# A change to a kernel

A Trainium2 kernel in raw Bass. Each change is traced through the code before it is run; then its result is given, and at the end why.

## The inputs

From the reference program:

~~~python
D_MODEL = 1024
BATCH = 1
SEQ = 256
DEPTH = 2
CTX_LEN = 256
GRID_W = 64
N_HEADS = 8
N_KV_HEADS = 2
HEAD_DIM = 64
ATTN_W = N_HEADS * HEAD_DIM
KV_W = N_KV_HEADS * HEAD_DIM
CONV_W = D_MODEL - ATTN_W
MIX_W = ATTN_W + CONV_W
IN_W = ATTN_W + 2 * KV_W + 2 * CONV_W
CONV_K = 31
D_FF = 2816
N_EXPERTS = 8
TOP_K = 2
Q_BLOCK = 128
ROPE_THETA = 10000.0
EPS = 1e-6
kernel_name = "hybrid_attn_conformer_moe_prefix_dit"
_drawn_inputs = setup_inputs
def setup_inputs(seed: int = 0) -> dict:
    key = jax.random.key(seed)
    ks = jax.random.split(key, 32)
    f32 = jnp.float32
    n_dense = (DEPTH + 1) // 2
    n_moe = DEPTH // 2
    def nrm(k, shape, scale):
        return jax.random.normal(k, shape, f32) * scale
    return dict(
        x=nrm(ks[0], (BATCH, SEQ, D_MODEL), 1.0),
        c=nrm(ks[1], (BATCH, D_MODEL), 1.0),
        ctx=nrm(ks[2], (BATCH, CTX_LEN, D_MODEL), 1.0),
        c_ctx=nrm(ks[3], (D_MODEL,), 1.0),
        w_ada=nrm(ks[4], (DEPTH, D_MODEL, 6 * D_MODEL), D_MODEL ** -0.5),
        b_ada=nrm(ks[5], (DEPTH, 6 * D_MODEL), 0.01),
        norm1_g=1.0 + nrm(ks[6], (DEPTH, D_MODEL), 0.01),
        w_in=nrm(ks[7], (DEPTH, D_MODEL, IN_W), D_MODEL ** -0.5),
        q_norm_g=1.0 + nrm(ks[8], (DEPTH, HEAD_DIM), 0.01),
        k_norm_g=1.0 + nrm(ks[9], (DEPTH, HEAD_DIM), 0.01),
        dw_w=nrm(ks[10], (DEPTH, CONV_K, CONV_W), CONV_K ** -0.5),
        dw_b=nrm(ks[11], (DEPTH, CONV_W), 0.01),
        conv_ln_g=1.0 + nrm(ks[12], (DEPTH, CONV_W), 0.01),
        conv_ln_b=nrm(ks[13], (DEPTH, CONV_W), 0.01),
        w_out=nrm(ks[14], (DEPTH, MIX_W, D_MODEL), MIX_W ** -0.5),
        norm2_g=1.0 + nrm(ks[15], (DEPTH, D_MODEL), 0.01),
        ffn_w1=nrm(ks[16], (n_dense, D_MODEL, D_FF), D_MODEL ** -0.5),
        ffn_w3=nrm(ks[17], (n_dense, D_MODEL, D_FF), D_MODEL ** -0.5),
        ffn_w2=nrm(ks[18], (n_dense, D_FF, D_MODEL), D_FF ** -0.5),
        router_w=nrm(ks[19], (n_moe, D_MODEL, N_EXPERTS), D_MODEL ** -0.5),
        router_b=nrm(ks[20], (n_moe, N_EXPERTS), 0.01),
        exp_w1=nrm(ks[21], (n_moe, N_EXPERTS, D_MODEL, D_FF), D_MODEL ** -0.5),
        exp_w3=nrm(ks[22], (n_moe, N_EXPERTS, D_MODEL, D_FF), D_MODEL ** -0.5),
        exp_w2=nrm(ks[23], (n_moe, N_EXPERTS, D_FF, D_MODEL), D_FF ** -0.5),
        final_g=1.0 + nrm(ks[24], (D_MODEL,), 0.01),
    )
def setup_inputs(seed=0):
    import zlib
    import numpy as np
    out = dict(_drawn_inputs(seed))
    spreads = {}
    factors = {'norm1_g': 8.0,
     'q_norm_g': 8.0,
     'k_norm_g': 8.0,
     'dw_b': 8.0,
     'conv_ln_g': 4.259,
     'conv_ln_b': 5.171,
     'router_b': 30.343,
     'final_g': 32.361,
     'norm2_g': 3.202}
    for name, (base, spread) in spreads.items():
        noise = np.random.default_rng([zlib.crc32(name.encode()), seed]).standard_normal(out[name].shape)
        drawn = base * np.exp(spread * noise) if base else spread * noise
        out[name] = __import__('jax').numpy.asarray(drawn.astype(out[name].dtype))
    for name, factor in factors.items():
        out[name] = (out[name] * factor).astype(out[name].dtype)
    return out
~~~

## The kernel

This version passes the check below. Parts that the changes do not touch are left out, as marked.

~~~python
from contextlib import ExitStack
import concourse.bass as bass
from concourse import mybir
ALU = mybir.AluOpType
ACT = mybir.ActivationFunctionType
F32 = mybir.dt.float32
F32R = mybir.dt.float32r
AX = mybir.AxisListType.X
P = 128
D = 1024
KT = D // P
S = 256
TT = 2 * S
HD = 64
NQ = 512
NC = 4
INW = 1792
TAPS = 31
PAD = TAPS // 2
FF = 2816
NF = FF // P
# ... lines 22 to 26 left out
SLOTS = 5
SLOT = 2 * 3 * D
OFF = [s * SLOT for s in range(SLOTS)]
TAIL = OFF[4] + SLOT
# ... lines 31 to 36 stand in the diff
CH = 6
TILES = [4, 4, 4, 4, 4, 2]
NG = NE * CH
# ... lines 40 to 66 left out
def backbone(nc, t, out):
    with ExitStack() as ctx:
# ... lines 69 to 74 left out
        ring = sb("weight_ring", RING)
# ... lines 76 to 84 left out
        scr = sb("scratch", 8192)
# ... lines 86 to 88 left out
        vec2 = sb("vec2", 56)
        dwt = sb("conv_weights", 248)
        rows = scr[:, 0:4 * P]
        qk_g = sb("qk_gain", 4)
        mod = sb("modulation", 2 * 96)
        gain = sb("norm_gain", 4 * 16)
        silu_c = sb("silu_c", 2 * KT + 32)
# ... lines 96 to 105 left out
        bank = [ctx.enter_context(nc.psum_tensor(f"bank{i}", [P, 512], F32)) for i in range(8)]
        xv = xT[:, :].rearrange("p (c t) -> p c t", c=KT)
        hv = hT[:, :].rearrange("p (c t) -> p c t", c=KT)
        xtok = hT[:, :].rearrange("p (n d) -> p n d", n=4)
        def const(name):
            i = CONSTS.index(name) * P
            return con[:, i:i + P]
        ident = const("ident")
# ... lines 114 to 117 left out
        ypad = scr[:, 3584:3584 + 8 * (S + 2 * PAD)].rearrange("p (c s t) -> p c s t", c=NC, s=2)
        o = 3584 + 8 * (S + 2 * PAD)
        tmpA = [scr[:, o:o + 512], scr[:, o + 512:o + 1024]]
        diag = [scr[:, o + 1024:o + 1152], scr[:, o + 1152:o + 1280]]
        rstd = scr[:, o + 1280:o + 1792]
        assert o + 1792 + 4 * P <= 8192
        acc = [ring[:, TAIL + i * 512:TAIL + (i + 1) * 512] for i in range(NC)]
        tmpB = [ring[:, TAIL + 2048 + i * 512:TAIL + 2560 + i * 512] for i in range(2)]
# ... lines 126 to 147 left out
        frstd = scr[:, 4096:4096 + S]
        otok = xT[:, :].rearrange("p (n d) -> p n d", n=4)
        mods = [mod[:, l * 96:(l + 1) * 96].rearrange("p (m v) -> p m v", v=2) for l in range(2)]
# ... lines 151 to 157 stand in the diff
                 "qk_mm", "qk_sq", "qk_raw", "qk_stat", "qk_rstd", "qk_norm", "qk_rot", "roped",
                 "u_mm", "u_sig", "glu",
                 "conv_step", "sc_mm", "nb_ready", "exp_done", "diag_ready", "pt_mm", "pt_ready",
                 "pv_mm", "o_ready", "centred", "ln_sq", "ln_scaled", "mix_ready",
                 "wo_mm", "x1", "sq2", "scaled2", "h2_ready"]
        once = {n: sem(n) for n in ["st1", "st2", "ks_mm", "ks_ready", "v_mm", "v_ready", "conv3", "mean_mm", "var_mm"]}
        L = [{n: sem(f"{n}_{l}") for n in names} | once for l in range(2)]
# ... lines 165 to 167 left out
        f_mm, f_silu, a_ready, y_mm, x2 = sem("f_mm"), sem("f_silu"), sem("a_ready"), sem("y_mm"), sem("x2")
        hi_ready, lo_ready, y_part = sem("hi_ready"), sem("lo_ready"), sem("y_part")
# ... lines 170 to 180 left out
        filled = [sem(f"slot_filled_{s}") for s in range(SLOTS)]
# ... lines 182 to 184 left out
        def k_major(w, a, b):
            return w.rearrange("(k p) n -> p k n", p=P)[:, :, a:b]
        fills, slot_of = [], []
        def slot(n, k, w, at=0, halves=False):
            s = slot_of[n]
            a = at if halves else OFF[s] + at
            return (slot_r[s] if halves else ring)[:, a:a + k * w].rearrange("p (k n) -> p k n", k=k)
        def fill(parts, free, s):
            n = len(fills)
# ... lines 194 to 228 stand in the diff
        freed = []
        last = {}
        for n, (parts, free) in enumerate(fills):
            sl = slot_of[n]
# ... lines 233 to 239 stand in the diff
        def arrived(eng, n):
            eng.wait_ge(filled[slot_of[n]], landed[n])
        stage = slot_r[STAGE]
        h_hi = [stage[:, k * TT:(k + 1) * TT] for k in range(KT)]
        h_lo = [hT_r[:, k * TT:(k + 1) * TT] for k in range(KT)]
        piece_hi = [stage[:, 4096 + i * D:4096 + (i + 1) * D].rearrange("p (k n) -> p k n", k=KT) for i in range(2)]
        f2_hi = [slot_r[0][:, 4096 + i * D:4096 + (i + 1) * D] for i in range(2)]
# ... lines 247 to 249 left out
        def piece(h, halves=False):
            n, half = divmod(h, 2)
# ... lines 252 to 282 left out
        def _(sp):
# ... lines 284 to 307 left out
            def expert_weights(r):
                def first(g):
# ... lines 310 to 336 left out
        def _(pe):
            mm = pe.matmul
# ... lines 339 to 341 left out
            pe.transpose(bank[7][:, 120:176], rows[0:56, P:2 * P], ident[0:56, 0:56])
            pe.transpose(bank[7][:, 176:300], rows[0:124, 2 * P:3 * P], ident[0:124, 0:124])
            pe.transpose(bank[7][:, 300:424], rows[0:124, 3 * P:4 * P], ident[0:124, 0:124]).then_inc(vec_mm, 1)
            pe.wait_ge(x_in, 32)
            for c in range(KT):
                if c >= 2:
                    pe.wait_ge(xt_ready, c - 1)
# ... lines 349 to 373 stand in the diff
                    pe.wait_ge(sq, k + 1)
                    i = mm(bank[4][:, 0:T], const("mean_d"), hv[:, k, 0:T], start=(k == 0), stop=(k == KT - 1))
                i.then_inc(st, 1)
            for l in range(2):
# ... lines 378 to 394 stand in the diff
                    if i_ < 5:
                        j = i_
                        T = TQ if j < 4 else TT
# ... lines 398 to 407 stand in the diff
                        pe.wait_ge(m["qk_sq"], j + 1)
                        if j >= 2:
# ... lines 410 to 415 stand in the diff
                        if j >= 2:
# ... lines 417 to 455 stand in the diff
                        pe.wait_ge(m["exp_done"], u - 1)
                    key = qn[4] if c // 2 == hh else kswap
                    p0 = HD * hh
                    q0 = sg * S + qt * P
                    mm(bank[u % 2][:, 0:TT - k0 * P], qn[c][p0:p0 + HD, q0:q0 + P], key[p0:p0 + HD, k0 * P:TT],
                       start=True, stop=True).then_inc(m["sc_mm"], 1)
                score(0)
                for st in range(len(U) + 2):
                    u = st - 1
                    if 0 <= u < len(U):
# ... lines 466 to 469 left out
                        for kt in range(nk):
                            i = mm(bank[2 + u % 2][:, kt * P:(kt + 1) * P], tmpA[u % 2][:, kt * P:(kt + 1) * P],
                                   diag[u % 2], start=True, stop=True)
# ... lines 473 to 485 stand in the diff
                        kv = c // 2
                        nk = 4 - k0
                        pe.wait_ge(m["pt_ready"], u + 1)
                        ci = u // 4
                        if u % 4 == 0 and ci >= 2:
                            pe.wait_ge(m["o_ready"], ci - 1)
                        for kt in range(nk):
                            i = mm(bank[4 + ci % 2][HD * hh:HD * hh + HD, qt * P:(qt + 1) * P],
# ... lines 494 to 509 stand in the diff
                pe.wait_ge(m["mix_ready"], NC)
                for j in range(KT):
                    arrived(pe, F[l]["wo"][j // 4])
                    w = slot(F[l]["wo"][j // 4], KT, 512)
                    if j >= 4:
                        pe.wait_ge(m["x1"], ns * (j - 3))
# ... lines 516 to 518 left out
                    i.then_inc(m["wo_mm"], 1)
                norm_stats(m["sq2"], m["st2"], TQ)
                pe.wait_ge(m["x1"], ns * KT)
                pe.wait_ge(m["h2_ready"], ns * KT)
# ... lines 523 to 602 left out
            def experts(r):
                def turn(g):
                    pe.wait_ge(a_tok, NG * r + g + 1)
                    for q in range(TILES[g % CH]):
                        i = pe.transpose(bank[6][:, q * C:(q + 1) * C], act_tok[:, q * P:(q + 1) * P], ident)
                    i.then_inc(a_mm, 1)
# ... lines 609 to 687 left out
        def _(act):
# ... lines 689 to 700 left out
            def root(dst, bank_, T, stat, n, done):
                act.wait_ge(stat, n)
                f(dst[:, 0:T], bank_[:, 0:T], ACT.Sqrt, bias=eps[:, 0:1]).then_inc(done, 1)
            act.wait_ge(eps_ready, 1)
# ... lines 705 to 715 stand in the diff
            def shift(m, l, which, done, ready):
                n = 0
                for c in range(KT):
                    for sg in ([0, 1] if which == 0 else segs[l]):
                        act.wait_ge(m[done], n + 1)
                        h = hv[:, c, sg * S:(sg + 1) * S]
                        f(h, h, ACT.Identity, bias=mods[l][:, 24 * which + c, sg:sg + 1]).then_inc(m[ready], 1)
                        n += 1
                    if which == 1 and l == 0:
                        act.wait_ge(m[ready], n)
                        f(h_hi[c], hv[:, c, :], ACT.Copy).then_inc(hi_ready, 1)
            def piece_halves(h):
                if h >= 2:
                    act.wait_ge(f_mm, h - 1)
                if h % 4 == 0:
                    arrived(act, F[0]["w13"][h // 4])
                f(piece_hi[h % 2], piece(h), ACT.Copy).then_inc(hi_ready, 1)
            def second_halves(n):
                if n >= 2:
                    act.wait_ge(y_part, n - 1)
                if n % 2 == 0:
                    arrived(act, F[0]["w2"][n // 2])
                f(f2_hi[n % 2], f2_row(n), ACT.Copy).then_inc(hi_ready, 1)
                act.wait_ge(a_ready, n + 1)
                f(a_hi[n % 2], aT[n], ACT.Copy).then_inc(hi_ready, 1)
            def split_hi(v, end=UNITS):
                if v < end:
# ... lines 743 to 745 left out
                    f(hi_unit(v), raw_unit(v), ACT.Copy).then_inc(unit_hi, 1)
            for l in range(2):
                m = L[l]
                ns = len(segs[l])
                TQ = ns * S
                if l == 0:
                    act.wait_ge(xt_mm, KT)
                    act.wait_ge(xt_ready, KT)
                for c in range(KT):
# ... lines 755 to 768 stand in the diff
                        T = TQ if j < 4 else TT
# ... lines 770 to 775 stand in the diff
                        if j == 0:
                            act.wait_ge(m["scaled1"], 2 * KT)
# ... lines 778 to 808 stand in the diff
                            act.wait_ge(m["pt_mm"], st - 1)
                        n = TT - U[st][3] * P
                        f(tmpA[st % 2][:, 0:n], bank[st % 2][:, 0:n], ACT.Exp, bias=att[:, 32 + st:33 + st],
                          scale=HD ** -0.5, accum_out=att[:, 64 + st:65 + st]).then_inc(m["exp_done"], 1)
                    u = st - 1
                    if 0 <= u < len(U):
                        n = TT - U[u][3] * P
                        act.wait_ge(m["pt_mm"], u + 1)
                        if u >= 2:
                            act.wait_ge(m["pv_mm"], u - 1)
                        f(tmpB[u % 2][:, 0:n], bank[2 + u % 2][:, 0:n], ACT.Copy).then_inc(m["pt_ready"], 1)
                    u = st - 2
                    if 0 <= u < len(U) and u % 4 == 3:
                        c, _, _, _, sg = U[u]
# ... lines 823 to 838 stand in the diff
                else:
                    act.wait_ge(m["mix_ready"], NC)
                    for v in range(3):
                        split_hi(v)
                act.wait_ge(m["wo_mm"], KT)
                for c in range(KT):
                    act.wait_ge(m["x1"], ns * (c + 1))
                    f(hv[:, c, 0:TQ], xv[:, c, 0:TQ], ACT.Square).then_inc(m["sq2"], 1)
                act.wait_ge(m["ln_scaled"], NC)
                root(rstd, bank[4], TQ, m["st2"], l + 1, m["root"])
                shift(m, l, 1, "scaled2", "h2_ready")
                if l == 0:
                    for n in range(NF):
# ... lines 852 to 854 left out
                        act.wait_ge(f_mm, 2 * n + 1)
                        f(aT[n], bank[n % 2][:, :], ACT.Silu).then_inc(f_silu, 1)
# ... lines 857 to 867 left out
            def experts(r):
# ... lines 869 to 885 left out
                def rows_out(e):
# ... lines 887 to 889 left out
                    for d in range(2):
                        f(y_hi[:, d * 512:(d + 1) * 512], bank[4 + d][0:C, :], ACT.Copy,
                          scale=gate_col[:, e % 2:e % 2 + 1]).then_inc(yh_ready, 1)
# ... lines 893 to 930 left out
        def _(dve):
            chain = [0]
            def link(ins):
                chain[0] += 1
                ins.then_inc(dve_chain, 1)
                dve.wait_ge(dve_chain, chain[0])
            ts, tt, stt = dve.tensor_scalar, dve.tensor_tensor, dve.scalar_tensor_tensor
# ... lines 938 to 944 left out
            def scale(m, l, which, src, done, T):
# ... lines 946 to 958 left out
            def piece_rest(h):
                dve.wait_ge(hi_ready, piece_count(h))
                tt(piece(h, True), piece(h), piece_hi[h % 2].bitcast(F32), ALU.subtract).then_inc(lo_ready, 1)
            def second_rest(n):
                dve.wait_ge(hi_ready, second_count(n, 0))
                tt(f2_row(n, True), f2_row(n), f2_hi[n % 2].bitcast(F32), ALU.subtract).then_inc(lo_ready, 1)
                dve.wait_ge(hi_ready, second_count(n, 1))
                tt(a_lo[n], aT[n], a_hi[n % 2].bitcast(F32), ALU.subtract).then_inc(lo_ready, 1)
            def modulation(l, b):
                m = L[l]
                dve.wait_ge(m["mod_t"], b + 1)
                lo = 16 * b
                bias = vec1[:, l * 48 + lo:l * 48 + lo + 16].rearrange("p (m v) -> p m v", v=1).to_broadcast([P, 16, 2])
                ps = bank[7][:, :].rearrange("p (m q) -> p m q", q=32)[:, :, 0:2]
                link(tt(mods[l][:, lo:lo + 16, :], ps, bias, ALU.add))
                which, s0 = {0: (0, 8), 1: (0, 8), 2: (1, 32)}[b]
                g = vec2[:, 16 * which + 8 * l:16 * which + 8 * l + 8]
                g = g.rearrange("p (m v) -> p m v", v=1).to_broadcast([P, KT, 2])
                stt(out=gains[l][which], in0=mods[l][:, s0:s0 + 8, :], scalar=1.0, in1=g,
                    op0=ALU.add, op1=ALU.mult).then_inc(m["mod_done"], 1)
                dve.wait_ge(m["mod_done"], b + 1)
            for l in range(2):
                m = L[l]
                ns = len(segs[l])
# ... lines 983 to 994 stand in the diff
                        j = st
                        T = TQ if j < 4 else TT
                        dve.wait_ge(m["qk_sq"], j + 1)
                        g = qk_g[:, 2 * l + j // 4:2 * l + j // 4 + 1]
                        ts(qn[j][:, 0:T], bank[j % 2][:, 0:T], g, None, ALU.mult).then_inc(m["qk_raw"], 1)
                    j = st - 1
                    if 0 <= j < 5:
                        T = TQ if j < 4 else TT
                        dve.wait_ge(m["root"], j + 2)
                        dve.reciprocal(rstd[:, 0:T], rstd[:, 0:T]).then_inc(m["qk_rstd"], 1)
                        dve.wait_ge(m["qk_rstd"], j + 1)
                        dve.wait_ge(m["qk_raw"], j + 1)
                        tt(qn[j][:, 0:T], qn[j][:, 0:T], rstd[:, 0:T], ALU.mult).then_inc(m["qk_norm"], 1)
                    j = st - 2
                    if 0 <= j < 5:
                        dve.wait_ge(m["qk_norm"], j + 1)
                        if j >= 2:
                            dve.wait_ge(m["roped"], j - 1)
                        tt(tmpB[j % 2][:, 0:S], qn[j][:, 0:S], cos, ALU.mult)
# ... lines 1014 to 1071 stand in the diff
                else:
                    for v in range(3):
                        split_lo(v)
                for c in range(KT):
                    dve.wait_ge(m["wo_mm"], c + 1)
                    for sg in segs[l]:
                        residual(bank[c % 4], l, c, 16, sg, m["x1"])
                dve.wait_ge(m["x1"], ns * KT)
                dve.wait_ge(m["root"], 8)
                link(dve.reciprocal(rstd[:, 0:TQ], rstd[:, 0:TQ]))
                scale(m, l, 1, "x1", "scaled2", TQ)
                if l == 0:
                    for c in range(KT):
                        dve.wait_ge(hi_ready, h_count(c))
                        tt(h_lo[c], hv[:, c, :], h_hi[c].bitcast(F32), ALU.subtract).then_inc(lo_ready, 1)
# ... lines 1087 to 1146 left out
            def experts(r):
# ... lines 1148 to 1175 left out
                def add(e, pr):
                    dve.wait_ge(misc_mm, scatter_step(e, r) + pr + 1)
                    dst = fT[:, 2 * pr:2 * pr + 2, :]
# ... lines 1179 to 1270 left out
~~~

## The check

Each version is built for the chip and then run in the instruction-level simulator with its race detector on. The run must end, and the outputs must be finite and agree with the reference within bounds. A version can fail by a data race, a semaphore race, a deadlock, NaN or inf, wrong values, a read of memory that it has not written, or a refusal by the build. The simulator fills memory that was never written with NaN and refuses most reads of bytes that still belong to an earlier tile.

## Change 1, to the kernel above

~~~diff
--- before.py
+++ after.py
@@ -31,6 +31,7 @@
 RING = TAIL + 3 * D
 MOE0 = 56
 STAGE = SLOTS - 1
+LN = 9
 UNIT = 2048
 RAW = 11
 HIS = 5
@@ -151,7 +152,8 @@
         gains = [[gain[:, (2 * l + i) * 16:(2 * l + i + 1) * 16].rearrange("p (m v) -> p m v", v=2)
                   for i in range(2)] for l in range(2)]
         silu_cv = silu_c[:, 0:2 * KT].rearrange("p (k v) -> p k v", v=2)
-        mrow = [acc[0], acc[1]]
+        mrow = [ring[:, OFF[2] + 4096 + i * 512:OFF[2] + 4608 + i * 512] for i in range(2)]
+        conv_sq = [ring[:, OFF[0] + 4096 + i * 512:OFF[0] + 4608 + i * 512] for i in range(NC)]
         cdiag = [scr[:, o + 1792 + i * P:o + 1792 + (i + 1) * P] for i in range(4)]
         names = ["mod_mm", "mod_row", "mod_t", "mod_done", "cd_ready", "cd_mm", "sq1", "root",
                  "scaled1", "h1_ready",
@@ -194,35 +196,38 @@
             slot_of.append(s)
             fills.append(([(slot(n, k, w, at), src) for k, w, at, src in parts], free))
             return n
-        F = [{}, {}]
-        for l in range(2):
+        F = [{"ada": []}, {"ada": []}]
+        def ada(l, n, s):
+            F[l]["ada"].append(fill([(KT, 512, 0, k_major(t["w_ada"][l], 512 * n, 512 * (n + 1)))],
+                                    (L[l]["mod_mm"], n + 1), s))
+        def projections(l, s_u, s_qkv):
             m = L[l]
-            first = len(fills)
-            def turn():
-                return (len(fills) - first) % SLOTS
-            def ada(n):
-                fill([(KT, 512, 0, k_major(t["w_ada"][l], 512 * n, 512 * (n + 1)))], (m["mod_mm"], n + 1), turn())
-            F[l]["ada"] = []
-            for n in range(4):
-                F[l]["ada"].append(len(fills))
-                ada(n)
-            F[l]["qkv"] = fill([(KT, 768, 0, k_major(t["w_in"][l], 0, 768))], (m["v_mm"], l + 1), turn())
             F[l]["u"] = [fill([(KT, 256, 0, k_major(t["w_in"][l], 768 + 256 * i, 1024 + 256 * i)),
                                (KT, 256, KT * 256, k_major(t["w_in"][l], 1280 + 256 * i, 1536 + 256 * i))],
-                              (m["u_mm"], 2 * i + 2), turn()) for i in range(2)]
-            for n in range(4, 12):
-                F[l]["ada"].append(len(fills))
-                ada(n)
+                              (m["u_mm"], 2 * i + 2), s_u[i]) for i in range(2)]
+            F[l]["qkv"] = fill([(KT, 768, 0, k_major(t["w_in"][l], 0, 768))], (m["v_mm"], l + 1), s_qkv)
+        def out_projection(l, s):
             F[l]["wo"] = [fill([(KT, 512, 0, k_major(t["w_out"][l], 512 * i, 512 * i + 512))],
-                               (m["wo_mm"], 4 * i + 4), turn()) for i in range(2)]
-            if l == 0:
-                F[l]["w13"] = [fill([(KT, 256, 0, k_major(t["ffn_w1"][0], 256 * g, 256 * g + 256)),
-                                     (KT, 256, KT * 256, k_major(t["ffn_w3"][0], 256 * g, 256 * g + 256))],
-                                    (f_mm, 4 * g + 4), (g + 2) % STAGE) for g in range(NF // 2)]
-                F[l]["w2"] = [fill([(2, D, 0, t["ffn_w2"][0][256 * g:256 * g + 256, :]
-                                     .rearrange("(k p) n -> p k n", p=P))],
-                                   (y_part, 2 * g + 2) if g < NF // 2 - 1 else (y_mm, KT),
-                                   (NF // 2 + g + 2) % STAGE) for g in range(NF // 2)]
+                               (L[l]["wo_mm"], 4 * i + 4), s[i]) for i in range(2)]
+        for n in range(4):
+            ada(0, n, n)
+        projections(0, [4, 0], 1)
+        for n in range(4):
+            ada(0, 4 + n, 2 + n % 2)
+        for n in range(4):
+            ada(0, 8 + n, [4, 2, 3][n % 3])
+        for n in range(12):
+            ada(1, n, [2, 3, 4][n % 3])
+        out_projection(0, [0, 1])
+        F[0]["w13"] = [fill([(KT, 256, 0, k_major(t["ffn_w1"][0], 256 * g, 256 * g + 256)),
+                             (KT, 256, KT * 256, k_major(t["ffn_w3"][0], 256 * g, 256 * g + 256))],
+                            (f_mm, 4 * g + 4), (g + 2) % STAGE) for g in range(NF // 2)]
+        F[0]["w2"] = [fill([(2, D, 0, t["ffn_w2"][0][256 * g:256 * g + 256, :]
+                             .rearrange("(k p) n -> p k n", p=P))],
+                           (y_part, 2 * g + 2) if g < NF // 2 - 1 else (y_mm, KT),
+                           (NF // 2 + g + 2) % STAGE) for g in range(NF // 2)]
+        projections(1, [2, 3], STAGE)
+        out_projection(1, [0, 1])
         assert len(fills) == MOE0
         level = [0] * SLOTS
         landed = []
@@ -233,7 +238,7 @@
             level[sl] += 16 * len(parts)
             landed.append(level[sl])
             if sl == STAGE and sl in last and last[sl] < F[0]["w2"][0] < n:
-                freed.append((y_mm, KT))
+                freed.append((f_mm, 2 * NF))
             else:
                 freed.append(fills[last[sl]][1] if sl in last else None)
             last[sl] = n
@@ -349,25 +354,24 @@
                 for n in range(4):
                     i = pe.transpose(bank[c % 2][:, n * P:(n + 1) * P], xtok[:, n, c * P:(c + 1) * P], ident)
                 i.then_inc(xt_mm, 1)
-            def modulate(l, b):
+            def modulate(l, b, n):
                 m = L[l]
-                if b:
-                    pe.wait_ge(m["mod_row"], b)
-                for n in range(4):
-                    arrived(pe, F[l]["ada"][4 * b + n])
-                    w = slot(F[l]["ada"][4 * b + n], KT, 512)
-                    for k in range(KT):
-                        for j in range(4):
-                            i = mm(bank[6][32 * j:32 * j + 32, n * P:(n + 1) * P], silu_c[:, 2 * k:2 * k + 32],
-                                   w[:, k, j * P:(j + 1) * P], start=(k == 0), stop=(k == KT - 1))
-                    i.then_inc(m["mod_mm"], 1)
+                if n == 0 and l + b:
+                    pe.wait_ge(L[l if b else 0]["mod_row"], b if b else 3)
+                arrived(pe, F[l]["ada"][4 * b + n])
+                w = slot(F[l]["ada"][4 * b + n], KT, 512)
+                for k in range(KT):
+                    for j in range(4):
+                        i = mm(bank[6][32 * j:32 * j + 32, n * P:(n + 1) * P], silu_c[:, 2 * k:2 * k + 32],
+                               w[:, k, j * P:(j + 1) * P], start=(k == 0), stop=(k == KT - 1))
+                i.then_inc(m["mod_mm"], 1)
             def turn_modulation(l, b):
                 m = L[l]
                 pe.wait_ge(m["mod_row"], b + 1)
-                if b:
-                    pe.wait_ge(m["mod_done"], b)
+                if l + b:
+                    pe.wait_ge(L[l if b else 0]["mod_done"], b if b else 3)
                 for n in range(4):
-                    i = pe.transpose(bank[7][:, n * P:(n + 1) * P], mrow[b % 2][:, n * P:(n + 1) * P], ident)
+                    i = pe.transpose(bank[7][:, n * P:(n + 1) * P], mrow[(3 * l + b) % 2][:, n * P:(n + 1) * P], ident)
                 i.then_inc(m["mod_t"], 1)
             def norm_stats(sq, st, T):
                 for k in range(KT):
@@ -378,17 +382,39 @@
                 m = L[l]
                 ns = len(segs[l])
                 TQ = ns * S
+                norm_stats(m["sq1"], m["st1"], TT)
                 if l == 0:
-                    norm_stats(m["sq1"], m["st1"], TT)
                     pe.wait_ge(silu_ready, 2)
-                    modulate(l, 0)
-                else:
-                    pe.wait_ge(x2, 2 * 4)
-                    modulate(l, 0)
-                    pe.wait_ge(x2, 2 * KT)
-                    norm_stats(m["sq1"], m["st1"], TT)
-                turn_modulation(l, 0)
+                    for n in range(4):
+                        modulate(0, 0, n)
+                    turn_modulation(0, 0)
                 pe.wait_ge(m["h1_ready"], 2 * KT)
+                for c in range(NC):
+                    arrived(pe, F[l]["u"][c // 2])
+                    w = slot(F[l]["u"][c // 2], 2 * KT, 256)
+                    if c >= 2:
+                        pe.wait_ge(m["glu"], c - 1)
+                    for half in range(2):
+                        for k in range(KT):
+                            i = mm(bank[2 * half + c % 2][:, 0:TQ],
+                                   w[:, half * KT + k, (c % 2) * P:(c % 2 + 1) * P], hv[:, k, 0:TQ],
+                                   start=(k == 0), stop=(k == KT - 1))
+                        if half:
+                            i.then_inc(m["u_mm"], 1)
+                        if l == 0:
+                            if c + half:
+                                modulate(0, 1 + (2 * c + half - 1) // 4, (2 * c + half - 1) % 4)
+                            if c == 3 and half == 0:
+                                turn_modulation(0, 1)
+                def conv_tap(k):
+                    pe.wait_ge(m["cd_ready"], k + 1)
+                    mm(bank[6][:, 0:S], cdiag[k % 4], ypad[:, 3, 0, k:k + S],
+                       start=(k == 0), stop=(k == TAPS - 1)).then_inc(m["cd_mm"], 1)
+                def v_rows(n):
+                    for k in range(KT):
+                        i = mm(bank[7][:, n * P:(n + 1) * P], hv[:, k, n * P:(n + 1) * P],
+                               slot(F[l]["qkv"], KT, 768)[:, k, 640:768], start=(k == 0), stop=(k == KT - 1))
+                    return i
                 arrived(pe, F[l]["qkv"])
                 w = slot(F[l]["qkv"], KT, 768)
                 for i_ in range(7):
@@ -398,10 +424,18 @@
                         if j >= 2:
                             pe.wait_ge(m["qk_sq"], j - 1)
                             pe.wait_ge(m["qk_raw"], j - 1)
+                        else:
+                            pe.wait_ge(m["glu"], 3 + j)
                         for k in range(KT):
                             i = mm(bank[j % 2][:, 0:T], w[:, k, j * P:(j + 1) * P], hv[:, k, 0:T],
                                    start=(k == 0), stop=(k == KT - 1))
                         i.then_inc(m["qk_mm"], 1)
+                    if i_ == 5:
+                        if l == 0:
+                            pe.wait_ge(m["mod_done"], 3)
+                            pe.wait_ge(L[1]["mod_done"], 1)
+                        v_rows(0)
+                        v_rows(1)
                     j = i_ - 1
                     if 0 <= j < 5:
                         T = TQ if j < 4 else TT
@@ -410,6 +444,12 @@
                             pe.wait_ge(m["qk_rstd"], j - 1)
                         mm(bank[2 + j % 2][:, 0:T], const("mean_head"), tmpA[j % 2][:, 0:T],
                            start=True, stop=True).then_inc(m["qk_stat"], 1)
+                    if i_ == 6:
+                        v_rows(2)
+                        v_rows(3).then_inc(m["v_mm"], 1)
+                        if l == 0:
+                            modulate(1, 2, 0)
+                            modulate(1, 2, 1)
                     j = i_ - 2
                     if 0 <= j < 5:
                         pe.wait_ge(m["qk_norm"], j + 1)
@@ -417,39 +457,32 @@
                             pe.wait_ge(m["roped"], j - 1)
                         mm(bank[4 + j % 2][:, 0:S], const("rot"), qn[j][:, 0:S],
                            start=True, stop=True).then_inc(m["qk_rot"], 1)
-                for n in range(4):
-                    for k in range(KT):
-                        i = mm(bank[7][:, n * P:(n + 1) * P], hv[:, k, n * P:(n + 1) * P], w[:, k, 640:768],
-                               start=(k == 0), stop=(k == KT - 1))
-                i.then_inc(m["v_mm"], 1)
-                for c in range(NC):
-                    arrived(pe, F[l]["u"][c // 2])
-                    w = slot(F[l]["u"][c // 2], 2 * KT, 256)
-                    if c == 0:
-                        pe.wait_ge(m["qk_raw"], 5)
-                        pe.wait_ge(m["qk_sq"], 5)
-                        pe.wait_ge(m["qk_rstd"], 5)
-                    if c >= 2:
-                        pe.wait_ge(m["glu"], c - 1)
-                    for half in range(2):
-                        for k in range(KT):
-                            i = mm(bank[2 * half + c % 2][:, 0:TQ],
-                                   w[:, half * KT + k, (c % 2) * P:(c % 2 + 1) * P], hv[:, k, 0:TQ],
-                                   start=(k == 0), stop=(k == KT - 1))
-                    i.then_inc(m["u_mm"], 1)
+                    if l == 0 and i_ == 0:
+                        modulate(0, 2, 3)
+                    if l == 0 and i_ == 1:
+                        turn_modulation(0, 2)
+                        modulate(1, 0, 0)
+                        modulate(1, 0, 1)
+                    if l == 0 and i_ == 2:
+                        modulate(1, 0, 2)
+                        modulate(1, 0, 3)
+                    if l == 0 and i_ == 3:
+                        turn_modulation(1, 0)
+                        modulate(1, 1, 0)
+                        modulate(1, 1, 1)
+                    if l == 0 and i_ == 4:
+                        modulate(1, 1, 2)
+                        modulate(1, 1, 3)
+                    if l == 1:
+                        for k in range(3 * i_, 3 * i_ + 3):
+                            conv_tap(k)
                 pe.wait_ge(m["roped"], 5)
                 mm(bank[5][:, :], const("halves"), qn[4], start=True, stop=True).then_inc(m["ks_mm"], 1)
                 pe.wait_ge(m["v_ready"], l + 1)
-                modulate(l, 1)
-                turn_modulation(l, 1)
-                modulate(l, 2)
-                turn_modulation(l, 2)
+                if l == 0:
+                    turn_modulation(1, 1)
                 U = units(l)
-                pe.wait_ge(m["glu"], NC)
                 pe.wait_ge(m["ks_ready"], l + 1)
-                pe.wait_ge(m["mod_done"], 3)
-                per = -(-TAPS // len(U))
-                k = 0
                 def score(u):
                     c, hh, qt, k0, sg = U[u]
                     if u >= 2:
@@ -473,13 +506,31 @@
                         i.then_inc(m["pt_mm"], 1)
                     if st + 1 < len(U):
                         score(st + 1)
-                    for _ in range(per):
-                        if k < TAPS:
-                            pe.wait_ge(m["cd_ready"], k + 1)
-                            mm(bank[7][:, 0:TQ].rearrange("p (s t) -> p s t", s=ns), cdiag[k % 4],
-                               ypad[:, 3, 0:ns, k:k + S], start=(k == 0), stop=(k == TAPS - 1)
-                               ).then_inc(m["cd_mm"], 1)
-                        k += 1
+                    if l == 0 and st == 1:
+                        modulate(1, 2, 2)
+                    if l == 0 and st == 3:
+                        modulate(1, 2, 3)
+                    if l == 0 and st == 6:
+                        turn_modulation(1, 2)
+                    if l == 1 and st < TAPS - 21 - 5:
+                        conv_tap(21 + 2 * st)
+                        conv_tap(22 + 2 * st)
+                    if st == LN:
+                        if l == 0:
+                            pe.wait_ge(m["conv_step"], 4 * TAPS)
+                            pe.wait_ge(L[1]["mod_done"], 3)
+                        else:
+                            pe.wait_ge(m["conv_step"], 3 * TAPS)
+                            pe.wait_ge(m["conv3"], 1)
+                        for c in range(NC):
+                            i = mm(bank[7][:, 0:TQ], const("mean_conv"), acc[c][:, 0:TQ], start=(c == 0), stop=(c == 3))
+                        i.then_inc(m["mean_mm"], 1)
+                    if st == LN + 3:
+                        for c in range(NC):
+                            pe.wait_ge(m["ln_sq"], c + 1)
+                            i = mm(bank[6][:, 0:TQ], const("mean_conv"), conv_sq[c][:, 0:TQ],
+                                   start=(c == 0), stop=(c == 3))
+                        i.then_inc(m["var_mm"], 1)
                     u = st - 2
                     if 0 <= u < len(U):
                         c, hh, qt, k0, sg = U[u]
@@ -494,16 +545,6 @@
                                    vtok[:, k0 + kt, kv * HD:(kv + 1) * HD], tmpB[u % 2][:, kt * P:(kt + 1) * P],
                                    start=(kt == 0), stop=(kt == nk - 1))
                         i.then_inc(m["pv_mm"], 1)
-                pe.wait_ge(m["conv_step"], 3 * TAPS)
-                pe.wait_ge(m["conv3"], l + 1)
-                for c in range(NC):
-                    i = mm(bank[7][:, 0:TQ], const("mean_conv"), acc[c][:, 0:TQ], start=(c == 0), stop=(c == 3))
-                i.then_inc(m["mean_mm"], 1)
-                for c in range(NC):
-                    pe.wait_ge(m["ln_sq"], c + 1)
-                    i = mm(bank[6][:, 0:TQ], const("mean_conv"), (tmpA + tmpB)[c][:, 0:TQ],
-                           start=(c == 0), stop=(c == 3))
-                i.then_inc(m["var_mm"], 1)
                 pe.wait_ge(m["exp_done"], len(U))
                 pe.wait_ge(m["pt_ready"], len(U))
                 pe.wait_ge(m["o_ready"], len(U) // 4)
@@ -705,11 +746,12 @@
             act.wait_ge(vec_ready, 1)
             for v in range(2):
                 f(silu_cv[:, :, v], vec1[:, 96 + 8 * v:104 + 8 * v], ACT.Silu).then_inc(silu_ready, 1)
-            def modulation_rows(m, b):
+            def modulation_rows(l, b):
+                m = L[l]
                 act.wait_ge(m["mod_mm"], 4 * b + 4)
-                if b == 2:
-                    act.wait_ge(m["mod_t"], 1)
-                f(mrow[b % 2], bank[6][:, :], ACT.Copy).then_inc(m["mod_row"], 1)
+                if 3 * l + b >= 2:
+                    act.wait_ge(L[1 if l and b == 2 else 0]["mod_t"], [0, 0, 1, 2, 3, 1][3 * l + b])
+                f(mrow[(3 * l + b) % 2], bank[6][:, :], ACT.Copy).then_inc(m["mod_row"], 1)
             for c in range(KT):
                 act.wait_ge(xt_mm, c + 1)
                 f(xv[:, c, :], bank[c % 2][:, :], ACT.Copy).then_inc(xt_ready, 1)
@@ -755,14 +797,23 @@
                     if l == 1:
                         act.wait_ge(x2, 2 * c + 2)
                     f(hv[:, c, :], xv[:, c, :], ACT.Square).then_inc(m["sq1"], 1)
+                root(rstd, bank[4], TT, m["st1"], l + 1, m["root"])
                 if l == 0:
-                    root(rstd, bank[4], TT, m["st1"], l + 1, m["root"])
-                    modulation_rows(m, 0)
-                else:
-                    modulation_rows(m, 0)
-                    root(rstd, bank[4], TT, m["st1"], l + 1, m["root"])
-                act.wait_ge(m["mod_done"], 1)
+                    modulation_rows(0, 0)
+                    act.wait_ge(m["mod_done"], 1)
                 shift(m, l, 0, "scaled1", "h1_ready")
+                def conv_diagonal(k):
+                    if k >= 4:
+                        act.wait_ge(m["cd_mm"], k - 3)
+                    f(cdiag[k % 4], ident, ACT.Copy, scale=dwt[:, 124 * l + 4 * k + 3:124 * l + 4 * k + 4]
+                      ).then_inc(m["cd_ready"], 1)
+                for c in range(NC):
+                    act.wait_ge(m["u_mm"], c + 1)
+                    if c >= 2:
+                        act.wait_ge(m["glu"], c - 1)
+                    f(tmpA[c % 2][:, 0:TQ], bank[2 + c % 2][:, 0:TQ], ACT.Sigmoid).then_inc(m["u_sig"], 1)
+                    if l == 0 and c == 1:
+                        modulation_rows(0, 1)
                 for st in range(6):
                     j = st
                     if j < 5:
@@ -770,6 +821,8 @@
                         act.wait_ge(m["qk_mm"], j + 1)
                         if j >= 2:
                             act.wait_ge(m["qk_stat"], j - 1)
+                        else:
+                            act.wait_ge(m["glu"], 3 + j)
                         f(tmpA[j % 2][:, 0:T], bank[j % 2][:, 0:T], ACT.Square).then_inc(m["qk_sq"], 1)
                     j = st - 1
                     if j >= 0:
@@ -778,31 +831,28 @@
                         else:
                             act.wait_ge(m["qk_norm"], j)
                         root(rstd, bank[2 + j % 2], TQ if j < 4 else TT, m["qk_stat"], j + 1, m["root"])
+                    if l == 0 and st == 0:
+                        modulation_rows(0, 2)
+                    if l == 0 and st == 2:
+                        modulation_rows(1, 0)
+                    if l == 0 and st == 4:
+                        modulation_rows(1, 1)
+                    if l == 1:
+                        for k in range(3 * st, 3 * st + 3):
+                            conv_diagonal(k)
                 act.wait_ge(m["v_mm"], l + 1)
                 f(scr[:, 3072:3584], bank[7][:, :], ACT.Copy).then_inc(m["v_ready"], 1)
-                act.wait_ge(m["qk_stat"], 5)
-                for c in range(NC):
-                    act.wait_ge(m["u_mm"], c + 1)
-                    if c >= 2:
-                        act.wait_ge(m["glu"], c - 1)
-                    f(tmpA[c % 2][:, 0:TQ], bank[2 + c % 2][:, 0:TQ], ACT.Sigmoid).then_inc(m["u_sig"], 1)
+                if l == 1:
+                    for k in range(18, 21):
+                        conv_diagonal(k)
                 act.wait_ge(m["ks_mm"], l + 1)
                 f(kswap, bank[5][:, :], ACT.Copy).then_inc(m["ks_ready"], 1)
-                modulation_rows(m, 1)
-                modulation_rows(m, 2)
                 U = units(l)
-                act.wait_ge(m["glu"], NC)
                 act.wait_ge(m["roped"], 5)
-                per = -(-TAPS // len(U))
-                k = 0
                 for st in range(len(U) + 2):
-                    for _ in range(per):
-                        if k < TAPS:
-                            if k >= 4:
-                                act.wait_ge(m["cd_mm"], k - 3)
-                            f(cdiag[k % 4], ident, ACT.Copy, scale=dwt[:, 124 * l + 4 * k + 3:124 * l + 4 * k + 4]
-                              ).then_inc(m["cd_ready"], 1)
-                        k += 1
+                    if l == 1 and st < TAPS - 21 - 5:
+                        conv_diagonal(21 + 2 * st)
+                        conv_diagonal(22 + 2 * st)
                     if st < len(U):
                         act.wait_ge(m["nb_ready"], st + 1)
                         if st >= 2:
@@ -823,16 +873,20 @@
                         act.wait_ge(m["pv_mm"], u + 1)
                         f(hv[:, c, sg * S:(sg + 1) * S], bank[4 + (u // 4) % 2][:, 0:S],
                           ACT.Copy).then_inc(m["o_ready"], 1)
-                act.wait_ge(m["pt_mm"], len(U))
-                act.wait_ge(m["pv_mm"], len(U))
-                for c in range(NC):
-                    act.wait_ge(m["centred"], c + 1)
-                    f((tmpA + tmpB)[c][:, 0:TQ], acc[c][:, 0:TQ], ACT.Square).then_inc(m["ln_sq"], 1)
-                root(rstd, bank[6], TQ, m["var_mm"], l + 1, m["root"])
-                for c in range(NC):
-                    act.wait_ge(m["ln_scaled"], c + 1)
-                    f(hv[:, NC + c, 0:TQ], acc[c][:, 0:TQ], ACT.Silu, bias=vec2[:, 48 + 4 * l + c:49 + 4 * l + c],
-                      scale=vec2[:, 40 + 4 * l + c:41 + 4 * l + c]).then_inc(m["mix_ready"], 1)
+                    if l == 0 and st == 4:
+                        modulation_rows(1, 2)
+                    if st == LN + 1:
+                        for c in range(NC):
+                            act.wait_ge(m["centred"], c + 1)
+                            f(conv_sq[c][:, 0:TQ], acc[c][:, 0:TQ], ACT.Square).then_inc(m["ln_sq"], 1)
+                    if st == LN + 3:
+                        root(rstd, bank[6], TQ, m["var_mm"], l + 1, m["root"])
+                    if st == LN + 5:
+                        for c in range(NC):
+                            act.wait_ge(m["ln_scaled"], c + 1)
+                            f(hv[:, NC + c, 0:TQ], acc[c][:, 0:TQ], ACT.Silu,
+                              bias=vec2[:, 48 + 4 * l + c:49 + 4 * l + c],
+                              scale=vec2[:, 40 + 4 * l + c:41 + 4 * l + c]).then_inc(m["mix_ready"], 1)
                 if l == 0:
                     piece_halves(0)
                     piece_halves(1)
@@ -983,12 +1037,52 @@
                 TQ = ns * S
                 dve.wait_ge(m["root"], 1)
                 link(dve.reciprocal(rstd[:, 0:TT], rstd[:, 0:TT]))
-                modulation(l, 0)
                 if l == 0:
+                    modulation(0, 0)
                     dve.wait_ge(xt_ready, KT)
                 scale(m, l, 0, "x", "scaled1", TT)
                 dve.memset(ypad[:, :, :, 0:PAD], 0.0)
                 link(dve.memset(ypad[:, :, :, PAD + S:], 0.0))
+                def gated_unit(c):
+                    dve.wait_ge(m["u_sig"], c + 1)
+                    a = bank[c % 2][:, 0:TQ].rearrange("p (s t) -> p s t", s=ns)
+                    b = tmpA[c % 2][:, 0:TQ].rearrange("p (s t) -> p s t", s=ns)
+                    tt(ypad[:, c, 0:ns, PAD:PAD + S], a, b, ALU.mult).then_inc(m["glu"], 1)
+                def conv(groups):
+                    n = 0
+                    for group in groups:
+                        for k in range(TAPS):
+                            for c in group:
+                                src = ypad[:, c, 0:ns, k:k + S]
+                                dst = acc[c][:, 0:TQ].rearrange("p (s t) -> p s t", s=ns)
+                                wk = dwt[:, 124 * l + 4 * k + c:124 * l + 4 * k + c + 1]
+                                if k == 0:
+                                    dve.wait_ge(m["glu"], c + 1)
+                                    i = ts(dst, src, wk, vec2[:, 32 + 4 * l + c:33 + 4 * l + c], ALU.mult, ALU.add)
+                                else:
+                                    dve.wait_ge(m["conv_step"], n + 1 - len(group))
+                                    i = stt(out=dst, in0=src, scalar=wk, in1=dst, op0=ALU.mult, op1=ALU.add)
+                                i.then_inc(m["conv_step"], 1)
+                                n += 1
+                                yield
+                taps = conv([(0, 1), (2, 3)] if l == 0 else [(0, 1, 2)])
+                def conv_steps(count):
+                    for _ in range(count):
+                        next(taps, None)
+                gated_unit(0)
+                gated_unit(1)
+                if l == 0:
+                    conv_steps(28)
+                    gated_unit(2)
+                    conv_steps(26)
+                    gated_unit(3)
+                    modulation(0, 1)
+                    conv_steps(8)
+                else:
+                    gated_unit(2)
+                    conv_steps(18)
+                    gated_unit(3)
+                    conv_steps(14)
                 dve.wait_ge(vec_in, 16 * 10)
                 for st in range(7):
                     if st < 5:
@@ -1014,58 +1108,42 @@
                         dve.wait_ge(m["qk_rot"], j + 1)
                         link(tt(tmpB[j % 2][:, S:TT], bank[4 + j % 2][:, 0:S], sin, ALU.mult))
                         tt(qn[j][:, 0:S], tmpB[j % 2][:, 0:S], tmpB[j % 2][:, S:TT], ALU.add).then_inc(m["roped"], 1)
-                for c in range(NC):
-                    dve.wait_ge(m["u_sig"], c + 1)
-                    a = bank[c % 2][:, 0:TQ].rearrange("p (s t) -> p s t", s=ns)
-                    b = tmpA[c % 2][:, 0:TQ].rearrange("p (s t) -> p s t", s=ns)
-                    tt(ypad[:, c, 0:ns, PAD:PAD + S], a, b, ALU.mult).then_inc(m["glu"], 1)
-                def conv():
-                    n = 0
-                    for k in range(TAPS):
-                            for c in range(3):
-                                src = ypad[:, c, 0:ns, k:k + S]
-                                dst = acc[c][:, 0:TQ].rearrange("p (s t) -> p s t", s=ns)
-                                wk = dwt[:, 124 * l + 4 * k + c:124 * l + 4 * k + c + 1]
-                                if k == 0:
-                                    dve.wait_ge(m["glu"], c + 1)
-                                    i = ts(dst, src, wk, vec2[:, 32 + 4 * l + c:33 + 4 * l + c], ALU.mult, ALU.add)
-                                else:
-                                    dve.wait_ge(m["conv_step"], n - 2)
-                                    i = stt(out=dst, in0=src, scalar=wk, in1=dst, op0=ALU.mult, op1=ALU.add)
-                                i.then_inc(m["conv_step"], 1)
-                                n += 1
-                                yield
-                modulation(l, 1)
-                modulation(l, 2)
-                taps = conv()
+                    if l == 0 and st == 1:
+                        modulation(0, 2)
+                    if l == 0 and st == 3:
+                        modulation(1, 0)
+                    conv_steps((7 if l == 0 else 3) if st < 5 else 0)
+                if l == 0:
+                    modulation(1, 1)
                 U = units(l)
-                per = -(-3 * TAPS // len(U))
                 for st in range(len(U)):
                     n = TT - U[st][3] * P
                     dve.wait_ge(m["sc_mm"], st + 1)
                     link(dve.reduce_max(att[:, st:st + 1], bank[st % 2][:, 0:n], AX))
                     ts(att[:, 32 + st:33 + st], att[:, st:st + 1], -HD ** -0.5, None,
                        ALU.mult).then_inc(m["nb_ready"], 1)
-                    for _ in range(per):
-                        next(taps, None)
+                    conv_steps(4 if l == 0 else 6)
                     dve.wait_ge(m["exp_done"], st + 1)
                     link(dve.reciprocal(att[:, 96 + st:97 + st], att[:, 64 + st:65 + st]))
                     if st >= 2:
                         dve.wait_ge(m["pt_mm"], st - 1)
                     ts(diag[st % 2], ident, att[:, 96 + st:97 + st], None, ALU.mult).then_inc(m["diag_ready"], 1)
-                for _ in taps:
-                    pass
-                dve.wait_ge(m["cd_mm"], TAPS)
-                ts(acc[3][:, 0:TQ], bank[7][:, 0:TQ], vec2[:, 35 + 4 * l:36 + 4 * l], None,
-                   ALU.add).then_inc(m["conv3"], 1)
-                dve.wait_ge(m["mean_mm"], l + 1)
-                for c in range(NC):
-                    tt(acc[c][:, 0:TQ], acc[c][:, 0:TQ], bank[7][:, 0:TQ], ALU.subtract).then_inc(m["centred"], 1)
-                dve.wait_ge(m["centred"], NC)
-                dve.wait_ge(m["root"], 7)
-                link(dve.reciprocal(rstd[:, 0:TQ], rstd[:, 0:TQ]))
-                for c in range(NC):
-                    tt(acc[c][:, 0:TQ], acc[c][:, 0:TQ], rstd[:, 0:TQ], ALU.mult).then_inc(m["ln_scaled"], 1)
+                    if l == 0 and st == 7:
+                        modulation(1, 2)
+                    if l == 1 and st == LN - 1:
+                        dve.wait_ge(m["cd_mm"], TAPS)
+                        ts(acc[3][:, 0:TQ], bank[6][:, 0:TQ], vec2[:, 35 + 4 * l:36 + 4 * l], None,
+                           ALU.add).then_inc(m["conv3"], 1)
+                    if st == LN + 1:
+                        dve.wait_ge(m["mean_mm"], l + 1)
+                        for c in range(NC):
+                            tt(acc[c][:, 0:TQ], acc[c][:, 0:TQ], bank[7][:, 0:TQ], ALU.subtract).then_inc(m["centred"], 1)
+                    if st == LN + 4:
+                        dve.wait_ge(m["root"], 7)
+                        link(dve.reciprocal(rstd[:, 0:TQ], rstd[:, 0:TQ]))
+                        for c in range(NC):
+                            dve.wait_ge(m["centred"], c + 1)
+                            tt(acc[c][:, 0:TQ], acc[c][:, 0:TQ], rstd[:, 0:TQ], ALU.mult).then_inc(m["ln_scaled"], 1)
                 if l == 0:
                     piece_rest(0)
                     piece_rest(1)
~~~

### Trace

**Step 1. Hunks in order.**
- Constants: `LN = 9` added.
- `mrow` moves from `acc[0:2]` to slot 2, offset 4096; new `conv_sq` lies in slot 0, offset 4096.
- Fills: explicit slots and a new order. The freed entry for STAGE becomes `(f_mm, 2 * NF)`.
- PE `modulate(l, b, n)` and `turn_modulation`: banks 6 and 7, one fill per call.
- PE layer head: `x2` waits removed, the u projection moves before qk, and `conv_tap` (bank 6) and `v_rows` (bank 7) appear.
- PE qk loop: `glu` waits, interleaved modulations, and in layer 1 three taps per trip.
- PE attention: taps 21 to 30, mean at st 9, variance at st 12.
- ACT: row copies, `conv_diagonal`, sigmoids before the squares, layer norm inside the unit loop.
- DVE: `gated_unit`, grouped `conv`, counted `conv_steps`, `conv3` only in layer 1.

**Step 2. Do the new ring regions overlap fills?** SLOT = 6144. Slot 2 receives ada (8*512 = 4096), w13 (4096), w2 (2048) and layer 1's u (4096); the 6144-wide qkv goes to slots 1 and 4. `mrow` at 4096..5120 of slot 2 stays clear of them. `conv_sq` covers 4096..6144 of slot 0, whose fills are also at most 4096 wide. `f2_hi` has the same offsets, but it is written after layer 0's `var_mm` and read before `x2` completes. The fill total is 24 + 6 + 4 + 22 = 56 = MOE0.

**Step 3. Fill order against consumption.** Fills 0-3 take slots 0-3, u takes 4 and 0, qkv takes 1. ada(0,4..7) take 2,3,2,3 and ada(0,8..11) take 4,2,3,4. ada(0,8) in slot 4 waits for `u_mm >= 2`. PE consumes it at c=2, half=1: index 2*2+1-1 = 4, so b=2, n=0. By then c=1 has incremented `u_mm` to 2. ada(0,11) waits for `mod_mm >= 9`, given at that same call. ada(1,0) in slot 2 waits for 10. The last, ada(1,11) in slot 4, waits for layer 1's `mod_mm >= 9`, given by `modulate(1, 2, 0)` at i_=6, while its use comes at st=3. No cycle here.

**Step 4. Layer 0 modulation handshakes.** PE at b=2, n=0 waits for `mod_row >= 2`. ACT makes that copy after sigmoid c=1, on `mod_mm >= 8`, which PE gives at c=2, half=0 (index 3). PE's own wait there is `glu >= 1`, satisfied by `gated_unit(0)`. The row buffers alternate by 3l+b; for block (1,0) the list gives `mod_t >= 2`, the last reader of `mrow[1]`. For (1,2), `L[1]["mod_t"] >= 1` frees `mrow[1]` likewise.
DVE runs `modulation(0, 2)` at st=1 after PE's i_=1 turn, and `modulation(1, 0)` at st=3 after the i_=3 turn. ACT's `modulation_rows(1, 1)` at st=4 needs PE's i_=4, whose rot j=2 needs `qk_norm >= 3`, coming from DVE st=3 and ACT's root at st=3. This proceeds.

**Step 5. Bank 7 in layer 0.** `v_rows(0)` waits for layer 0 `mod_done >= 3` and layer 1 `mod_done >= 1`, so the earlier readers are finished. `turn_modulation(1, 1)` follows `v_ready`. The mean at st 9 follows `L[1]["mod_done"] >= 3`; DVE gives that at st=7 after PE's turn at st=6.

**Step 6. Counts in layer 0's convolution.** 28+26+8 = 62 steps, then 35, making 97. Four per unit covers the other 27 by st=6, so PE's wait for 124 at st=9 can be met. Each step with k > 0 waits for `n + 1 - len(group)`: with a group of two, step 2 waits for 1, and step 64 waits for 63. The accumulator dependence holds. The centred values come at DVE st=10, squares at ACT st=10, variance at PE st=12, root at ACT st=12, reciprocal at DVE st=13, Silu at ACT st=14. Each stage follows its producer.

**Step 7. Was the removed `x2` wait needed before bank 4?** Layer 1's `norm_stats` writes bank 4 after `sq1 >= 1`, which ACT gives after `x2 >= 2`. The bank of each FFN chunk stands in left-out lines. The former wait of 8 before writing bank 6 is compatible with chunks 0..3 lying in banks 4..7, which would put chunk 0 in bank 4; that is an inference, so this place stays open with low suspicion. Bank 6 and later uses follow `sq1 >= 8`, meaning all of `x2`.

**Step 8. Layer 1: who orders chunk 3 of `ypad` before `conv_tap`?** The writer is DVE's `gated_unit(3)`: `tt(ypad[:, c, 0:ns, PAD:PAD + S], ...).then_inc(m["glu"], 1)`, which makes `glu` 4. The DVE sequence for l=1 is units 0 and 1, then `gated_unit(2)`, `conv_steps(18)`, `gated_unit(3)`. Thus `glu` stands at 3 while 18 conv steps run.

The reader is PE's `mm(bank[6][:, 0:S], cdiag[k % 4], ypad[:, 3, 0, k:k + S], ...)`. Its only own wait is `cd_ready >= k + 1`. PE's u loop last waited for `glu >= 2` (c=3). At i_=0, j=0 the wait is `glu >= 3 + j`, that is 3. The stat, v and rot blocks are inactive at i_=0. Then `for k in range(3 * i_, 3 * i_ + 3)` issues taps 0, 1 and 2 in that same trip. The wait for `glu >= 4` comes only at i_=1, behind them on PE.

Does `cd_ready` carry the missing order? ACT at st=0 waits for `qk_mm >= 1` and `glu >= 3`, squares, skips the root because j=-1, then runs `conv_diagonal(0..2)`. With k < 4 there is no `cd_mm` wait. ACT's sigmoid c=3 waited for `glu >= 2`. ACT therefore knows only 3 as well. `u_sig >= 4` orders ACT before `gated_unit(3)`, the opposite direction.

**Step 9. Can another edge close it?** `arrived` for qkv concerns a DMA freed by `f_mm`, far earlier than this DVE write. `h1_ready` precedes the gating. The old code waited for `glu >= NC` on PE before any tap; that line is among the removals. Tap 0 reads columns 0..255 of the padded row, and the write covers 15..270, so they overlap in 241 columns. In time, 18 DVE steps of 256 elements stand before the write, against eight matmuls, one Square and one scaled copy before the read. The read is likely to come first and take layer 0's old row, which would also corrupt values. The bytes were written in layer 0, so NaN from fresh memory is not expected.

**Step 10. Remaining layer 1 places.** Taps run 3*7 = 21, then ten more over st 0..4, total 31; diagonals run 18+3+10 = 31. DVE steps are 32+15 = 47, then 46 more at six per unit, finished at st=7. `conv3` at st=8 waits for `cd_mm >= 31`. PE's `conv3 >= 1` matches its single increment. ACT's removed `mod_done` wait in layer 1 is covered by `scaled1`.

**Step 11. Weighing.** Layer 0 holds no printed fault. Layer 1's taps 0 to 2 read `ypad` chunk 3 with no order after `gated_unit(3)`, on every schedule. The race detector should report this before any comparison of outputs; wrong values would be the second effect. Bank 4 in step 7 is a weaker candidate of the same class. The forecast is a data race.

Verdict before the run: it fails with a data race (chance of passing: 4 in 100).

### Result

The version failed with a data race.

~~~text
RaceCondition: Single-core race (core 0)
READ(scratch) without proper synchronization with prior op WRITE(scratch) which is DVE instruction #539, but this READ is only synchronized with DVE instructions through #520.
Prior Instruction I-18021 : DVE TensorTensor wait:S[u_sig_1]>=4 out=[dt.float32@scratch_set+5315:[[8192, 128], [1, 256]]] in=[dt.float32@bank1_set:[[512, 128], [1, 256]], dt.float32@scratch_set+6384:[[8192, 128], [1, 256]]] op=AluOpType.mult  update:S[glu_1]++1
Current Instruction I-4609 :  PE Matmult wait:S[cd_ready_1]>=1 out=[dt.float32@bank6_set:[[512, 128], [1, 256]]] in=[dt.float32@scratch_set+5300:[[8192, 128], [1, 256]], dt.float32@scratch_set+7664:[[8192, 128], [1, 128]]] start_tensor_calc=True stop_tensor_calc=False tile_size=(128, 128) tile_position=(0, 0)  update:S[cd_mm_1]++1
~~~

## Trying a fix

Step 8 of the trace found it: PE tap 0 (I-4609, `cd_ready_1` >= 1) reads `ypad` chunk 3 at scratch 5300..5555, while DVE #539 (`u_sig_1` >= 4) writes 5315..5570 and PE is ordered only through #520. PE needs `glu` >= NC before the first tap.

~~~diff
--- before.py
+++ after.py
@@ -408,4 +408,6 @@
                                 turn_modulation(0, 1)
                 def conv_tap(k):
+                    if k == 0:
+                        pe.wait_ge(m["glu"], NC)
                     pe.wait_ge(m["cd_ready"], k + 1)
                     mm(bank[6][:, 0:S], cdiag[k % 4], ypad[:, 3, 0, k:k + S],
~~~

The wait puts `gated_unit(3)` before tap 0, and PE's order carries it to all 31 taps. It cannot deadlock: the fourth `glu` needs only sigmoid 3 and 18 convolution steps, none of which waits for a tap. Bank 6, `cdiag` and `conv3` counts close in layer 1. The main risk is a second fault behind the first: left-out expert loads likely reuse ring slots whose last fill and reader in layer 1 have changed. Chance of passing: 66 in 100.

The patched version passed the check.

The pass, in the simulator and not on a chip, confirms that the wait closes the race. It cures the fault and gives up no overlap that was sound: PE's next statement after taps 0 to 2 in layer 1 already waits for `glu` 4 at `i_ = 1`. The forecast's second fault was a guess at left-out expert loads; the run raised none. The run reported no other fault.

## Why change 1 failed

The rule comes from the Trainium skill's architecture overview: engines run independently, and only a semaphore orders one after another. A wait on an engine that itself has seen only the third `glu` cannot pass on the fourth. Before the change, `pe.wait_ge(m["glu"], NC)` stood on PE before every tap. A chip could read stale columns too; the resulting values were not run.

The trace in hindsight. The forecast was right. Step 8 decided it, with PE and ACT both knowing only `glu` 3. Step 9 closed the other routes, and its 241 columns agree with the message's offsets and counts.

Step 9's "take layer 0's old row" is a guess, because left-out code between the layers may reuse that scratch; no run shows what tap 0 would read.

Step 7 rested on left-out bank assignments and stayed open. The patched version has the same bank 4 code, and its run raised no race there. The `(f_mm, 2 * NF)` entry was listed in step 1 and named in step 9, but never checked against the readers of slot 4; the same pass raised nothing on it.

To carry over. When a consumer is moved ahead of a block that held a wait for all chunks, compare the chunk index it reads with the highest count its own engine, or the engine that signals it, has waited for by then.
